# A change to a kernel

A Trainium2 kernel in raw Bass. Each change is traced through the code before it is run; then its result is given, and at the end why.

## The inputs

From the reference program:

~~~python
D_MODEL = 1024
BATCH = 1
SEQ = 1024
DEPTH = 1
DEC_BATCH = 8
DEC_SEQ = 16
PAST_LEN = 256
CHUNK = 64
N_MEM = 256
D_MIX = D_MODEL
D_RWKV = D_MIX // 2
RWKV_HEAD = 64
RWKV_HEADS = D_RWKV // RWKV_HEAD
W_LORA = 64
A_LORA = 64
G_LORA = 128
C_RWKV = 3 * D_RWKV + W_LORA + A_LORA + G_LORA
D_DIFF = D_MIX - D_RWKV
DIFF_HEADS = 4
DIFF_V = D_DIFF // DIFF_HEADS
DIFF_QK = DIFF_V // 2
C_DIFF_QK = DIFF_HEADS * 2 * DIFF_QK
C_DIFF = 2 * C_DIFF_QK + D_DIFF
C_IN = C_RWKV + C_DIFF
MEM_HEADS = 4
MEM_HEAD = D_MODEL // MEM_HEADS
N_GROUPS = 4
EXPERTS_PER_GROUP = 8
N_EXPERTS = N_GROUPS * EXPERTS_PER_GROUP
TOP_K = 2
D_EXPERT = D_MODEL // 2
MOE_BLOCK = 128
Q_BLOCK = 128
DEEPNORM_ALPHA = (2.0 * DEPTH) ** 0.25
DEEPNORM_BETA = (8.0 * DEPTH) ** -0.25
LN_EPS = 1e-5
RMS_EPS = 1e-5
RWKV_GN_EPS = 64e-5
NEG_INF = -1e30
kernel_name = 'hybrid_rwkv7_diffattn_hmoe_stream'
~~~

The reference program's inputs, by name, type and shape:

~~~text
x_prompt: float32 [1, 1024, 1024]
x_sample: float32 [8, 16, 1024]
mem_prompt: float32 [1, 256, 1024]
cache_diff_k: float32 [1, 8, 4, 256, 128]
cache_diff_v: float32 [1, 8, 4, 256, 128]
cache_mem_k: float32 [1, 8, 256, 1024]
cache_mem_v: float32 [1, 8, 256, 1024]
state_rwkv: float32 [1, 8, 8, 64, 64]
state_shift: float32 [1, 8, 1, 1792]
w_in: float32 [1, 1024, 3328]
rwkv_mu: float32 [1, 1792]
rwkv_w0: float32 [1, 512]
rwkv_w2: float32 [1, 64, 512]
rwkv_a0: float32 [1, 512]
rwkv_a2: float32 [1, 64, 512]
rwkv_g2: float32 [1, 128, 512]
rwkv_k_k: float32 [1, 512]
rwkv_k_a: float32 [1, 512]
rwkv_r_k: float32 [1, 8, 64]
rwkv_ln_w: float32 [1, 512]
rwkv_ln_b: float32 [1, 512]
diff_lq1: float32 [1, 64]
diff_lk1: float32 [1, 64]
diff_lq2: float32 [1, 64]
diff_lk2: float32 [1, 64]
diff_subln: float32 [1, 128]
w_out: float32 [1, 1024, 1024]
ln1_g: float32 [1, 1024]
ln1_b: float32 [1, 1024]
mem_wq: float32 [1, 1024, 1024]
mem_wk: float32 [1, 1024, 1024]
mem_wv: float32 [1, 1024, 1024]
mem_wo: float32 [1, 1024, 1024]
ln2_g: float32 [1, 1024]
ln2_b: float32 [1, 1024]
moe_w_group: float32 [1, 1024, 4]
moe_b_group: float32 [1, 4]
moe_w_expert: float32 [1, 1024, 32]
moe_b_expert: float32 [1, 32]
moe_w1: float32 [1, 32, 1024, 512]
moe_w3: float32 [1, 32, 1024, 512]
moe_w2: float32 [1, 32, 512, 1024]
ln3_g: float32 [1, 1024]
ln3_b: float32 [1, 1024]
~~~

## The kernel

This version passes the check below. Parts that the changes do not touch are left out, as marked.

~~~python
from contextlib import ExitStack
import concourse.bass as bass
from concourse import mybir
F32 = mybir.dt.float32
I32 = mybir.dt.int32
U32 = mybir.dt.uint32
ALU = mybir.AluOpType
ACT = mybir.ActivationFunctionType
AX = mybir.AxisListType
ds = bass.ds
P = 128
D = 1024
KT = D // P
SEQ = 1024
PT = SEQ // P
DB, DS = 8, 16
T = SEQ + DB * DS
NT = T // P
# ... lines 19 to 25 left out
N_MEM = 256
NEG = -1e30
LAM_INIT = 0.2
ALPHA = 2.0 ** 0.25
LN_EPS = 1e-5
HALF = 512
def attention_heads(nc, xT, mixT, ident, io):
    c = ExitStack()
    with c:
        def sb(name, shape, dt=F32):
            return c.enter_context(nc.sbuf_tensor(name, shape, dt))
        sems = []
        def sem(name):
            sems.append(c.enter_context(nc.semaphore(name)))
            return sems[-1]
        wh = sb("w_head", [P, KT, 3, P])
        qT = sb("qT", [P, T + DS])
# ... lines 43 to 47 left out
        S = sb("scores", [P, 2, 2, SEQ])
        at = sb("attn", [P, 2, SEQ])
# ... lines 50 to 81 left out
        def _(sp):
# ... lines 83 to 86 left out
            with sp.Fori(0, HEADS) as h:
                sp.wait_ge(proj_done, 1 + h)
                for n in range(3):
                    sp.dma_start(wh[:, :, n, :], io["w_in_diff"][:, :, n, ds(h * P, P)]).then_inc(w_in_, 16)
# ... lines 91 to 98 left out
                sp.dma_start(io["out_diff_k_prompt"][ds(h, 1), :, :].rearrange("o (t p) d -> p (o t) d", p=P),
                             ktok[:, 0:PT, :]).then_inc(kv_out, 16)
                sp.dma_start(io["out_diff_v_prompt"][ds(h, 1), :, :].rearrange("o (t p) d -> p (o t) d", p=P),
                             v[:, 0:PT, :]).then_inc(kv_out, 16)
                sp.dma_start(io["out_diff_k_sample"][ds(h, 1), :, :].rearrange("o p d -> p (o d)"),
                             ktok[:, PT, :]).then_inc(kv_out, 16)
                sp.dma_start(io["out_diff_v_sample"][ds(h, 1), :, :].rearrange("o p d -> p (o d)"),
                             v[:, PT, :]).then_inc(kv_out, 16)
# ... lines 107 to 158 left out
                def link(ins):
                    at_link[0] += 1
                    ins.then_inc(dvec, 1)
                    dve.wait_ge(dvec, CHAIN * h + SETUP + at_link[0])
# ... lines 163 to 204 left out
        def _(act):
# ... lines 206 to 208 left out
            with act.Fori(0, HEADS) as h:
# ... lines 210 to 216 left out
                for n in range(3):
                    nc.scalar.copy(qT[:, CH * n:CH * n + CH], bank()[:, 0:CH]).then_inc(pj_evac, 1)
# ... lines 219 to 248 left out
                dst = mixT[:, ds(4 + h, 1), SEQ:T].rearrange("p o (b i) -> p (o b) i", i=DS)
                nc.scalar.activation(dst, src, ACT.Copy, scale=sub[:, 0:1]).then_inc(pj_evac, 1)
# ... lines 251 to 345 left out
XW = 1 + SEQ + DB * (DS + 1)
TW = DB * (DS + 1)
DECAY = 0.6065306597126334
def rwkv_projection(nc, xT, pool_dmas, pa_d, io):
    with ExitStack() as c:
        def sb(name, shape, dt=F32):
            return c.enter_context(nc.sbuf_tensor(name, shape, dt))
        sems = []
        def sem(name):
            sems.append(c.enter_context(nc.semaphore(name)))
            return sems[-1]
# ... lines 357 to 380 left out
        def _(pool):
            nc.gpsimd.memset(row[:, :, 0:1], 0.0).then_inc(zero, 1)
            pool.dma_start(shift[:], io["shiftT"]).then_inc(s_in, 16)
            with pool.Fori(0, NB // 2) as i:
                for b in range(2):
                    pool.wait_ge(full, 1 + 6 * i)
                    pool.dma_start(w[:, b, :, :].rearrange("p k (o n) -> p k o n", o=1),
                                 io["w_in_rwkv"][:, :, ds(2 * i + b, 1), :]).then_inc(w_got[b], 16)
        @block.scalar
        def _(act):
            act.nop().then_inc(row_ready, 1)
            act.wait_ge(s_in, 16)
            with act.Fori(0, NB // 2) as i:
                for b in range(2):
                    act.wait_ge(row_out, 16 + 32 * i)
                    for q, (c0, n) in enumerate(GROUPS):
# ... lines 397 to 399 left out
                        else:
                            dst = row[:, b, 1 + SEQ:XW].rearrange("p (b i) -> p b i", i=DS + 1)
                            src = ps[:, 3 * b + q, 0:n].rearrange("p (b i) -> p b i", i=DS)
                            nc.scalar.copy(dst[:, :, 1:DS + 1], src).then_inc(copied, 1)
# ... lines 404 to 422 left out
def rwkv(nc, mixT, ident, pa_d, io):
    with ExitStack() as c:
        def sb(name, shape, dt=F32):
            return c.enter_context(nc.sbuf_tensor(name, shape, dt))
        sems = []
        def sem(name):
            sems.append(c.enter_context(nc.semaphore(name)))
            return sems[-1]
# ... lines 431 to 494 left out
        o_mm, o_copied = of_group("o_ready"), of_group("o_copied")
# ... lines 496 to 509 left out
        def first(t):
            return isinstance(t, int) and t == 0
# ... lines 512 to 515 left out
        def each_tile(eng, front, solve, tail):
            front(0, 0, 0)
            solve(0, 0, 0)
            with eng.Fori(0, (PT - 2) // 2) as i:
                solve(2 * i + 1, 1, 0)
                solve(2 * i + 2, 0, 0)
            solve(PT - 1, 1, 0)
            solve(PT, 0, 1)
            tail(PT, 0)
        @block.sync
        def _(sp):
# ... lines 527 to 535 left out
            with sp.Fori(0, PT) as t:
                sp.wait_ge(x_used, 1 + t)
                sp.dma_start(x[:, :, 0:P + 1], pa_d[:, :, ds(P * t, P + 1)]).then_inc(x_got, 16)
            sp.wait_ge(x_used, 1 + PT)
            sp.dma_start(x[:, :, :], pa_d[:, :, 1 + SEQ:XW]).then_inc(x_got, 16)
            for g in range(2):
                sp.wait_ge(st_new[g], 2 * PT)
            sp.dma_start(io["out_state_prompt"], St[:, 0, :, :]).then_inc(st_out, 16)
            for g in range(2):
                sp.wait_ge(st_new[g], 2 * PT + 2)
# ... lines 546 to 605 left out
        FCH, VCH, TCH = 21, 2, 11
        @block.vector
        def _(dve):
            def chain(signal, before):
                at = [0]
                def link(ins):
                    at[0] += 1
                    ins.then_inc(signal, 1)
                    dve.wait_ge(signal, before + at[0])
# ... lines 615 to 786 left out
            def front(t, u, sample):
                shift(t, sample)
                lora_sums(t)
                channel_values(t, u, sample)
# ... lines 791 to 797 left out
        def _(act):
# ... lines 799 to 820 left out
            def output(t):
                act.wait_ge(o_tr, t + 1)
                nc.scalar.copy(mixT[:, 0:4, ds(P * t, P)], g4(ps[:, 3, :])).then_inc(o_mix, 1)
# ... lines 824 to 832 left out
            def solve(t, u, sample):
# ... lines 834 to 858 left out
                if sample:
                    for g in range(2):
                        act.wait_ge(o_mm[g], t + 1)
# ... lines 862 to 865 left out
                else:
                    for g in range(2):
                        act.wait_ge(o_mm[g], t + 1)
# ... lines 869 to 871 left out
            def front(t, u, sample):
                lora_inputs(t, u)
                rates(t)
                norm_roots(t)
                token_values(t, u)
# ... lines 877 to 880 left out
            each_tile(act, front, solve, tail)
        @block.tensor
        def _(pe):
            def lora(t, u):
                pe.wait_ge(lora_in, t + 1)
                if not isinstance(t, int) or t > 1:
# ... lines 887 to 897 left out
            def turns(t, u):
                pe.wait_ge(ch_ready, t + 1)
                for n in range(4):
                    if n >= 2:
                        pe.wait_ge(tr_copied, 4 * t + n - 1)
                    for q in range(4):
                        src = (beta[:, u, q, :], kap[:, u, q, :], kr[:, u, q, 0, :], sh[:, 8 + q, :])[n]
                        mm = nc.tensor.transpose(ps[:, (7, 3)[n % 2], P * q:P * q + P], src, ident[:])
# ... lines 906 to 911 left out
            def turn_output(t):
                pe.wait_ge(o_fin, t + 1)
                for q in range(4):
                    mm = nc.tensor.transpose(ps[:, 3, P * q:P * q + P],
                                             o[:, 2 * q:2 * q + 2, :].rearrange("p h k -> p (h k)"), ident[:])
# ... lines 917 to 935 left out
            def solve(t, u, sample):
                pe.wait_ge(tr_copied, 4 * t + 4)
                for g in range(2):
                    if not first(t):
# ... lines 940 to 947 left out
                for g in range(2):
                    pe.wait_ge(x0[g], t + 1)
                    for h in range(4):
                        mm = nc.tensor.transpose(ps[:, 4 * g + 1, P * h:P * h + P], XT[:, g, h, :], ident[:])
                    mm.then_inc(x_mm[g], 1)
                level(t, 1, sample)
                if not first(t):
                    bonus_and_gate(t - 1, 1 - u)
                level(t, 2, sample)
                if not first(t):
# ... lines 958 to 999 left out
                if not sample:
# ... lines 1001 to 1008 left out
                    for g in range(2):
# ... lines 1010 to 1022 left out
                        mm.then_inc(o_mm[g], 1)
# ... lines 1024 to 1029 left out
                else:
                    for q in range(4):
# ... lines 1032 to 1034 left out
                        for hf in range(2):
# ... lines 1036 to 1044 left out
                            if h == 3:
                                mm.then_inc(o_mm[g], 1)
# ... lines 1047 to 1059 left out
                        pe.wait_ge(st_new[g], 2 * PT + q % 2 + 1)
            def front(t, u, sample):
                lora(t, u)
                norms(t)
                turns(t, u)
# ... lines 1065 to 1072 left out
            each_tile(pe, front, solve, tail)
    return sems
FFN = 512
EXPERTS = 32
# ... lines 1077 to 1081 left out
LOGITS = GROUPS4 + EXPERTS
MH = 4
MSCALE = 1.0 / 16.0
def mix_and_norm(nc, mixT, h1_d, io):
    with ExitStack() as c:
        def sb(name, shape, dt=F32):
            return c.enter_context(nc.sbuf_tensor(name, shape, dt))
        def sem(name):
            return c.enter_context(nc.semaphore(name))
        w = sb("w_out", [P, KT, D])
        g, b = sb("ln1_g", [P, D]), sb("ln1_b", [P, D])
        ms = sb("mix_tile", [P, 3, KT, P])
        x = sb("x_tile", [P, 3, D])
        r = sb("residual", [P, 3, D])
        st = sb("ln_stats", [P, 3, 16])
        bn = sb("bn_stats", [P, 2, 6])
        ps = c.enter_context(nc.psum_tensor("ps_mix", [P, 3, D], F32))
# ... lines 1099 to 1107 left out
        def _(sp):
# ... lines 1109 to 1111 left out
            sp.dma_start(g[:], io["ln1_g"].broadcast_to([P, D])).then_inc(cin, 16)
            sp.dma_start(b[:], io["ln1_b"].broadcast_to([P, D])).then_inc(cin, 16)
            with sp.Fori(0, 3) as i:
                for u in range(3):
                    sp.wait_ge(normed, 1 + 3 * i)
                    sp.dma_start(x[:, u, :], io["x"][ds(3 * P * i + P * u, P), :]).then_inc(x_got[u], 16)
                for u in range(3):
                    sp.wait_ge(h_ready, 3 * i + u + 1)
                    sp.dma_start(h1_d[ds(3 * P * i + P * u, P), :], r[:, u, :]).then_inc(stored[u], 16)
# ... lines 1121 to 1123 left out
        def _(pool):
            pool.wait_ge(cin, 32)
            with pool.Fori(0, 3) as i:
                for u in range(3):
                    pool.wait_ge(mm_done, 1 + 3 * i)
                    nc.gpsimd.tensor_copy(ms[:, u, :, :], mixT[:, :, ds(3 * P * i + P * u, P)]).then_inc(staged, 1)
# ... lines 1130 to 1135 left out
        def _(pe):
            pe.nop().then_inc(mm_done, 1)
            pe.wait_ge(w_got, 16)
            with pe.Fori(0, 3) as i:
                for u in range(3):
                    pe.wait_ge(staged, 3 * i + u + 1)
                    pe.wait_ge(normed, 1 + 3 * i)
                    for n in range(2):
                        for k in range(KT):
                            mm = nc.tensor.matmul(ps[:, u, HALF * n:HALF * n + HALF], ms[:, u, k, :],
                                                  w[:, k, HALF * n:HALF * n + HALF], start=k == 0, stop=k == KT - 1)
                    mm.then_inc(mm_done, 1)
        @block.scalar
        def _(act):
            with act.Fori(0, 3) as i:
# ... lines 1151 to 1154 left out
        def _(dve):
            dve.nop().then_inc(normed, 1)
            with dve.Fori(0, 3) as i:
                at = [0]
                def link(ins):
                    at[0] += 1
                    ins.then_inc(ch, 1)
                    dve.wait_ge(ch, 15 * i + at[0])
                for u in range(3):
                    dve.wait_ge(x_got[u], 16 * i + 16)
                    dve.wait_ge(mm_done, 1 + 3 * i + u + 1)
                    dve.wait_ge(stored[u], 16 * i + 16)
                    link(nc.vector.scalar_tensor_tensor(r[:, u, :], x[:, u, :], ALPHA, ps[:, u, :], ALU.mult, ALU.add))
                    for n in range(2):
                        ins = nc.vector.bn_stats(bn[:, n, :], r[:, u, HALF * n:HALF * n + HALF])
                    link(ins)
                    dve.nop().then_inc(aggr_begun, 1)
                    link(nc.vector.bn_aggr(st[:, u, 0:2], bn[:].rearrange("p n s -> p (n s)")))
                    link(nc.vector.tensor_scalar(st[:, u, 2:3], st[:, u, 1:2], LN_EPS, None, ALU.add))
                    dve.nop().then_inc(var, 1)
                    dve.wait_ge(root, 3 * i + u + 1)
                    link(nc.vector.reciprocal(st[:, u, 4:5], st[:, u, 3:4]))
                    nc.vector.tensor_scalar(r[:, u, :], r[:, u, :], st[:, u, 0:1], st[:, u, 4:5], ALU.subtract,
                                            ALU.mult).then_inc(normed, 1)
def memory_and_router(nc, ident, L, h1_d, h2_d, io):
    with ExitStack() as c:
        def sb(name, shape, dt=F32):
# ... lines 1182 to 1200 stand in the diff
        pT = c.enter_context(nc.psum_tensor("pT", [P, D], F32))
        pM = c.enter_context(nc.psum_tensor("pM", [P, D], F32))
        pS = c.enter_context(nc.psum_tensor("pS", [P, 2 * D], F32))
        kv_done, kv_copied, kv_out = sem("mem_product"), sem("mem_copied"), sem("mem_stored")
        kv_in, w_in_ = sem("mem_weights_in"), sem("attention_weights_in")
        with nc.Block() as block:
            @block.sync
            def _(sp):
                for k in range(4):
                    sp.dma_start(S[:, 512 * k:512 * k + 512].rearrange("p (a t) -> p a t", a=2),
                                 io["memT"][:, 2 * k:2 * k + 2, :]).then_inc(kv_in, 16)
                sp.dma_start(wq[:], io["mem_wk"]).then_inc(kv_in, 16)
                sp.dma_start(wo[:], io["mem_wv"]).then_inc(kv_in, 16)
                sp.dma_start(g[:], io["ln2_g"].broadcast_to([P, D])).then_inc(w_in_, 16)
                sp.dma_start(b[:], io["ln2_b"].broadcast_to([P, D])).then_inc(w_in_, 16)
                sp.dma_start(wr[:, :, 0:GROUPS4], io["w_group"]).then_inc(w_in_, 16)
                sp.dma_start(wr[:, :, GROUPS4:LOGITS], io["w_expert"]).then_inc(w_in_, 16)
                sp.wait_ge(kv_copied, 4)
                sp.dma_start(io["out_mem_k"], cv[:, 0, :, :]).then_inc(kv_out, 16)
# ... lines 1220 to 1222 left out
                sp.dma_start(wq[:], io["mem_wq"]).then_inc(w_in_, 16)
# ... lines 1224 to 1227 left out
            def _(pe):
                pe.wait_ge(kv_in, 96)
                mT = S[:].rearrange("p (k t) -> p k t", k=KT)
                for n in range(8):
                    wgt, m, h = (wq, wo)[n // 4], n // 2 % 2, n % 2
                    if n >= 2:
                        pe.wait_ge(kv_copied, n - 1)
                    for k in range(KT):
                        mm = nc.tensor.matmul(pM[:, HALF * (n % 2):HALF * (n % 2) + HALF], mT[:, k, P * m:P * m + P],
                                              wgt[:, k, HALF * h:HALF * h + HALF], start=k == 0, stop=k == KT - 1)
                    mm.then_inc(kv_done, 1)
                pe.wait_ge(kv_copied, 4)
                for n in range(4):
                    for j in range(4):
                        kt, m = (4 * n + j) // 2, j % 2
                        mm = nc.tensor.transpose(pS[:, HALF * n + P * j:HALF * n + P * j + P],
                                                 cv[:, 0, m, P * kt:P * kt + P], ident[:])
                    mm.then_inc(kv_done, 1)
            @block.scalar
            def _(act):
                for n in range(8):
                    m, h = n // 2 % 2, n % 2
                    act.wait_ge(kv_done, n + 1)
                    dst = (cv[:, 0, m, HALF * h:HALF * h + HALF], mv[:, m, HALF * h:HALF * h + HALF])[n // 4]
                    nc.scalar.copy(dst, pM[:, HALF * (n % 2):HALF * (n % 2) + HALF]).then_inc(kv_copied, 1)
                for n in range(4):
                    act.wait_ge(kv_done, 9 + n)
# ... lines 1255 to 1301 stand in the diff
                pool.wait_ge(normed, t + 1)
                nc.gpsimd.tensor_tensor(r[:], r[:], g[:], ALU.mult).then_inc(scaled, 1)
                pool.wait_ge(scaled, t + 1)
# ... lines 1305 to 1369 stand in the diff
                pe.wait_ge(o_c, t + 1)
                for n in range(2):
                    for k in range(KT):
# ... lines 1373 to 1390 stand in the diff
                for n in range(2):
# ... lines 1392 to 1429 stand in the diff
                link(nc.vector.tensor_reduce(st[:, 0, 0:parts], pS[:, 0:w].rearrange("p (h m) -> p h m", m=N_MEM),
                                             AX.X, ALU.max))
                link(nc.vector.tensor_scalar(st[:, 1, 0:parts], st[:, 0, 0:parts], -MSCALE, None, ALU.mult))
                dve.nop().then_inc(s_max, 1)
                dve.wait_ge(s_exp, t + 1)
                link(nc.vector.reciprocal(st[:, 0, 0:parts], st[:, 2, 0:parts]))
                for h in range(parts):
# ... lines 1437 to 1447 stand in the diff
                dve.nop().then_inc(aggr_begun, 1)
                link(nc.vector.bn_aggr(st[:, 3, 0:2], bn[:].rearrange("p n s -> p (n s)")))
                link(nc.vector.tensor_scalar(st[:, 3, 2:3], st[:, 3, 1:2], LN_EPS, None, ALU.add))
                dve.nop().then_inc(var, 1)
                dve.wait_ge(root, t + 1)
# ... lines 1453 to 1467 stand in the diff
            return c.enter_context(nc.sbuf_tensor(name, shape, dt))
        def sem(name):
            return c.enter_context(nc.semaphore(name))
        bias = sb("router_bias", [P, LOGITS])
        gl, eg = sb("group_logits", [P, NT, 4]), sb("group_hot", [P, NT, 4])
        gt, io4 = sb("group_tmp", [P, NT, 4]), sb("iota_4", [P, 4])
        el, tmp, pos = sb("expert_logits", [P, NT, EXPERTS]), sb("expert_tmp", [P, NT, EXPERTS]), sb(
            "positions", [P, NT, EXPERTS])
        oh = sb("expert_hot", [P, 2, NT, EXPERTS])
        both = sb("both_hot", [P, NT, EXPERTS])
        io32, ioi = sb("iota_32", [P, EXPERTS]), sb("iota_int", [P, MAX_BLOCKS + 2], I32)
        s = sb("route_scalars", [P, 10, NT])
        m2 = sb("slots_float", [P, 2, NT])
        upper, ones = sb("strict_upper", [P, P]), sb("all_ones", [P, P])
        cnt, cnti = sb("expert_counts", [P, 6, EXPERTS]), sb("expert_counts_int", [P, EXPERTS], I32)
        cmp_ = sb("block_compare", [P, MAX_BLOCKS + 2, EXPERTS])
        iob, be = sb("iota_blocks", [P, MAX_BLOCKS + 2]), sb("block_expert_float", [P, MAX_BLOCKS + 2])
        tok = sb("token_numbers", [P, NT], I32)
        pair = sb("slot_values", [P, 2, NT, 3], I32)
# ... lines 1487 to 1496 left out
        def _(sp):
            sp.dma_start(bias[:, 0:4], io["b_group"].broadcast_to([P, 4])).then_inc(b_in, 16)
            sp.dma_start(bias[:, 4:LOGITS], io["b_expert"].broadcast_to([P, EXPERTS])).then_inc(b_in, 16)
# ... lines 1500 to 1503 left out
        def _(pool):
            nc.gpsimd.iota(ioi[:], pattern=[[1, W]], base=0, channel_multiplier=0).then_inc(io_done, 1)
            nc.gpsimd.iota(tok[:], pattern=[[P, NT]], base=0, channel_multiplier=1).then_inc(io_done, 1)
# ... lines 1507 to 1516 left out
            for t in range(NT):
# ... lines 1518 to 1521 left out
            pool.wait_ge(scat, 16 * 2 * NT)
        @block.tensor
        def _(pe):
# ... lines 1525 to 1527 left out
            nc.tensor.matmul(pr[:, 0:NT * EXPERTS], upper[:], flat, start=True, stop=True)
            nc.tensor.matmul(pc[:, 0:NT * EXPERTS], ones[:], flat, start=True, stop=True).then_inc(ranks, 1)
# ... lines 1530 to 1535 left out
        def _(dve):
            n = [0]
            def link(ins):
                n[0] += 1
                ins.then_inc(ch, 1)
                dve.wait_ge(ch, n[0])
            V = nc.vector
            def across(vec, k):
                return vec.rearrange("p (t o) -> p t o", o=1).broadcast_to([P, NT, k])
            def over(row, k):
                return row.rearrange("p (o k) -> p o k", o=1).broadcast_to([P, NT, k])
# ... lines 1547 to 1558 left out
            link(V.tensor_tensor(gl[:], L[:, :, 0:4], over(bias[:, 0:4], 4), ALU.add))
            link(V.tensor_tensor(el[:], L[:, :, 4:LOGITS], over(bias[:, 4:LOGITS], EXPERTS), ALU.add))
            first_of_max(gl[:], eg[:], gt[:], io4[:], 4, s[:, 0, :], s[:, 1, :])
            link(V.tensor_tensor(gt[:], gl[:], across(s[:, 0, :], 4), ALU.subtract))
            hot8 = eg[:].rearrange("p t (g o) -> p (t g) o", o=1).broadcast_to([P, NT * 4, PER_GROUP])
# ... lines 1564 to 1582 left out
            link(V.tensor_copy(pos[:].rearrange("p t e -> p (t e)"), pr[:, 0:NT * EXPERTS]))
            link(V.tensor_copy(cnt[:, 0, :], pc[:, 0:EXPERTS]))
            for t in range(1, NT):
# ... lines 1586 to 1614 left out
def experts(nc, ident, rt, pool_dmas, h2_d, y_d, io):
    with ExitStack() as c:
        def sb(name, shape, dt=F32):
            return c.enter_context(nc.sbuf_tensor(name, shape, dt))
        def sem(name):
            return c.enter_context(nc.semaphore(name))
        w1, w3, w2 = sb("w1", [P, 2, KT, FFN]), sb("w3", [P, 2, KT, FFN]), sb("w2", [P, 2, FFN // P, D])
        tk, gt = sb("slots_to_gather", [P, 2, 3], I32), sb("slots_to_scatter", [P, 2, 3], I32)
        xg = sb("gathered", [P, 2, D])
        xT = sb("gathered_T", [P, 2, KT, P])
        sg, hb, hT = sb("sigmoid", [P, 2, FFN]), sb("hidden", [P, 2, FFN]), sb("hidden_T", [P, 2, FFN // P, P])
        y = sb("expert_out", [P, 2, D])
        pT = c.enter_context(nc.psum_tensor("pT2", [P, 2, HALF], F32))
# ... lines 1628 to 1635 left out
        turned, xT_c, h_mm, sig, hid, h_turned, hT_c, y_mm, y_c, ch = (sem(n) for n in (
# ... lines 1637 to 1640 left out
        def passes(eng):
            return eng.value_load(rt["pairs"][0:1, 0:1], min_val=1, max_val=(MAX_BLOCKS + 1) // 2)
        @block.sync
        def _(sp):
            with sp.Fori(0, passes(sp)) as i:
                for u in range(2):
                    e = sp.value_load(rt["block_expert"][0:1, ds(2 * i + u, 1)], min_val=0, max_val=EXPERTS - 1)
                    sp.wait_ge(h_mm, 2 * i + u + 1)
                    sp.dma_start(w1[:, u, :, :].rearrange("p k (o n) -> p o k n", o=1),
                                 io["moe_w1"][:, ds(e, 1), :, :]).then_inc(w13_in[u], 16)
                    sp.dma_start(w3[:, u, :, :].rearrange("p k (o n) -> p o k n", o=1),
                                 io["moe_w3"][:, ds(e, 1), :, :]).then_inc(w13_in[u], 16)
                    sp.wait_ge(y_mm, 2 * i + u + 1)
                    sp.dma_start(w2[:, u, :, :].rearrange("p k (o n) -> p o k n", o=1),
                                 io["moe_w2"][:, ds(e, 1), :, :]).then_inc(w2_in[u], 16)
                for u in range(2):
                    sp.wait_ge(y_free, 1 + 2 * i)
                    sp.dma_start(gt[:, u, :], io["slots"][ds(2 * P * i + P * u, P), :]).then_inc(gt_in[u], 16)
        @block.gpsimd
        def _(pool):
            def gather(i, u):
                pool.dma_start(tk[:, u, :], io["slots"][ds(2 * P * i + P * u, P), :]).then_inc(tk_in[u], 16)
                pool.wait_ge(tk_in[u], 16 * i + 16)
                pool.nop().then_inc(gather_begun, 1)
                nc.gpsimd.indirect_dma_start(
                    out=xg[:, u, :], out_offset=None, in_=h2_d,
# ... lines 1667 to 1671 left out
            with pool.Fori(0, n) as i:
# ... lines 1673 to 1689 left out
        def _(pe):
# ... lines 1691 to 1693 left out
            with pe.Fori(0, passes(pe)) as i:
                def hidden(u):
                    pe.wait_ge(xg_in[u], 16 * i + 16)
                    for z in range(2):
                        pe.wait_ge(xT_c, 1 + 4 * i + 2 * u + z)
                        for k in range(4):
                            c0 = P * (4 * z + k)
                            mm = nc.tensor.transpose(pT[:, 0, P * k:P * k + P], xg[:, u, c0:c0 + P], ident[:])
# ... lines 1702 to 1705 left out
                    for z, w in enumerate((w1, w3)):
                        for k in range(KT):
                            mm = nc.tensor.matmul(pH[:, u, z, :], xT[:, u, k, :], w[:, u, k, :], start=k == 0,
                                                  stop=k == KT - 1)
                    mm.then_inc(h_mm, 1)
                def output(u):
                    pe.wait_ge(hid, 1 + 2 * i + u + 1)
                    pe.wait_ge(hT_c, 1 + 2 * i + u)
                    for k in range(4):
                        mm = nc.tensor.transpose(pT[:, 1, P * k:P * k + P], hb[:, u, P * k:P * k + P], ident[:])
                    mm.then_inc(h_turned, 1)
                    pe.wait_ge(hT_c, 1 + 2 * i + u + 1)
                    pe.wait_ge(w2_in[u], 16 * i + 16)
                    pe.wait_ge(y_c, 1 + 2 * i + u)
                    for z in range(2):
                        for k in range(4):
                            mm = nc.tensor.matmul(pY[:, z, :], hT[:, u, k, :], w2[:, u, k, HALF * z:HALF * z + HALF],
# ... lines 1723 to 1729 left out
        def _(act):
            for s in (xT_c, hT_c):
                act.nop().then_inc(s, 1)
            with act.Fori(0, passes(act)) as i:
                def rows(u):
                    for z in range(2):
                        act.wait_ge(turned, 1 + 4 * i + 2 * u + z + 1)
                        nc.scalar.copy(xT[:, u, 4 * z:4 * z + 4, :].rearrange("p k t -> p (k t)"),
                                       pT[:, 0, :]).then_inc(xT_c, 1)
# ... lines 1739 to 1745 left out
                for u in range(2):
                    act.wait_ge(h_turned, 2 * i + u + 1)
                    nc.scalar.copy(hT[:, u, :, :].rearrange("p k t -> p (k t)"), pT[:, 1, :]).then_inc(hT_c, 1)
        @block.vector
        def _(dve):
            for s in (hid, y_c):
                dve.nop().then_inc(s, 1)
            with dve.Fori(0, passes(dve)) as i:
# ... lines 1754 to 1764 left out
def combine(nc, h2_d, y_d, io):
    with ExitStack() as c:
        def sb(name, shape, dt=F32):
            return c.enter_context(nc.sbuf_tensor(name, shape, dt))
        def sem(name):
            return c.enter_context(nc.semaphore(name))
        g, b = sb("ln3_g", [P, D]), sb("ln3_b", [P, D])
        h, r = sb("h2_rows", [P, 3, D]), sb("out_rows", [P, 3, D])
        ya = sb("expert_rows", [P, 3, 2, D])
        st, bn = sb("ln3_stats", [P, 3, 16]), sb("bn_stats3", [P, 2, 6])
        cin = sem("ln3_in")
        h_in = [sem(f"h2_in_{u}") for u in range(3)]
# ... lines 1777 to 1783 left out
        def _(sp):
            for u in range(3):
                sp.nop().then_inc(stored[u], 16)
            sp.dma_start(g[:], io["ln3_g"].broadcast_to([P, D])).then_inc(cin, 16)
            sp.dma_start(b[:], io["ln3_b"].broadcast_to([P, D])).then_inc(cin, 16)
            with sp.Fori(0, 3) as i:
                for u in range(3):
                    sp.wait_ge(normed, 1 + 3 * i)
                    sp.dma_start(h[:, u, :], h2_d[ds(3 * P * i + P * u, P), :]).then_inc(h_in[u], 16)
                    sp.dma_start(ya[:, u, :, :], y_d[ds(6 * P * i + 2 * P * u, 2 * P), :].rearrange(
                        "(p z) n -> p z n", z=2)).then_inc(y_in[u], 16)
                for u in range(3):
                    sp.wait_ge(ready, 3 * i + u + 1)
                    sp.dma_start(io["out_y"][ds(3 * P * i + P * u, P), :], r[:, u, :]).then_inc(stored[u], 16)
# ... lines 1798 to 1800 left out
        def _(act):
            with act.Fori(0, 3) as i:
# ... lines 1803 to 1806 left out
        def _(dve):
            dve.nop().then_inc(normed, 1)
            dve.wait_ge(cin, 32)
            with dve.Fori(0, 3) as i:
                at = [0]
                def link(ins):
                    at[0] += 1
                    ins.then_inc(ch, 1)
                    dve.wait_ge(ch, 24 * i + at[0])
                for u in range(3):
                    dve.wait_ge(h_in[u], 16 * i + 16)
# ... lines 1818 to 1836 left out
def setup(nc, xT, ident, io):
    with nc.semaphore("x_in") as x_in, nc.semaphore("zeroed") as zeroed, nc.semaphore("ident_made") as made:
        sems = [x_in, zeroed, made]
        with nc.Block() as block:
# ... lines 1841 to 1845 left out
            def _(pool):
                nc.gpsimd.memset(ident[:], 0.0).then_inc(zeroed, 1)
# ... lines 1848 to 1858 left out
def program(nc, io):
    with ExitStack() as c:
        ident = c.enter_context(nc.sbuf_tensor("ident", [P, P], F32))
        L = c.enter_context(nc.sbuf_tensor("router_logits", [P, NT, LOGITS], F32))
        rt = {
            "slot": c.enter_context(nc.sbuf_tensor("choice_slots", [P, 2, NT], I32)),
            "block_expert": c.enter_context(nc.sbuf_tensor("block_expert", [P, MAX_BLOCKS + 2], I32)),
            "pairs": c.enter_context(nc.sbuf_tensor("block_pairs", [P, 1], I32)),
# ... lines 1867 to 1870 left out
        with nc.sbuf_tensor("mixT", [P, KT, T], F32) as mixT:
            with nc.sbuf_tensor("xT", [P, KT, T], F32) as xT:
                sems = setup(nc, xT, ident, io)
                sems += attention_heads(nc, xT, mixT, ident, io)
                sems += rwkv_projection(nc, xT, pool_dmas, io["pa"], io)
            sems += rwkv(nc, mixT, ident, io["pa"], io)
# ... lines 1877 to 1882 left out
def kernel(**inputs):
# ... lines 1884 to 1888 left out
    arrays, io = {}, {}
# ... lines 1890 to 1892 left out
        io[name] = nc.dram_tensor("in_" + name, array.shape, mybir.dt.from_np(array.dtype), kind="ExternalInput").ap()
        return io[name]
    def take(name, shape):
        io[name] = nc.dram_tensor(name, shape, F32, kind="ExternalOutput").ap()
# ... lines 1897 to 1921 left out
        io[n] = rows(give(n, a[n][0]))
# ... lines 1923 to 1934 left out
    io["h1"] = nc.dram_tensor("h1_rows", (T, D), F32, kind="Internal").ap()
# ... lines 1936 to 1942 left out
        io[n] = io[n + "_rows"].rearrange("(m p) n -> p m n", p=P)
# ... lines 1944 to 1952 left out
    sample = lambda o: o.reshape(HEADS, DB, DS, P).transpose(1, 0, 2, 3)[None]
# ... lines 1954 to 1959 left out
~~~

## The check

Each version is built for the chip and then run in the instruction-level simulator with its race detector on. The run must end, and the outputs must be finite and agree with the reference within bounds. A version can fail by a data race, a semaphore race, a deadlock, NaN or inf, wrong values, a read of memory that it has not written, or a refusal by the build. The simulator fills memory that was never written with NaN and refuses most reads of bytes that still belong to an earlier tile.

## Change 1, to the kernel above

~~~diff
--- before.py
+++ after.py
@@ -1182,19 +1182,19 @@
             return c.enter_context(nc.sbuf_tensor(name, shape, dt))
         def sem(name):
             return c.enter_context(nc.semaphore(name))
+        BUFS = 4
         wq, wo = sb("mem_wq", [P, KT, D]), sb("mem_wo", [P, KT, D])
         mkT, mv = sb("mem_kT", [P, KT, N_MEM]), sb("mem_v", [P, 2, D])
         g, b = sb("ln2_g", [P, D]), sb("ln2_b", [P, D])
         wr = sb("w_router", [P, KT, LOGITS])
-        h1 = sb("h1", [P, D])
-        hT = sb("h_T", [P, KT, P])
-        q = sb("mem_q", [P, D])
+        h1 = sb("h1", [P, 2, D])
+        hT, rT = sb("h1_T", [P, KT, P]), sb("h2_T", [P, KT, P])
         qT = sb("mem_qT", [P, KT, P + DS])
         S = sb("mem_probs", [P, 2 * D])
         PT_ = sb("mem_probs_T", [P, 16, P])
         oT = sb("mem_oT", [P, KT, P])
         r = sb("h2", [P, D])
-        ck, cv = sb("cache_mem_kT", [P, 2, KT, N_MEM]), sb("cache_mem_v", [P, 2, 2, D])
+        ck, cv = sb("cache_mem_kT", [P, BUFS, KT, N_MEM]), sb("cache_mem_v", [P, BUFS, 2, D])
         st = sb("mem_stats", [P, 4, 8])
         bn = sb("bn_stats2", [P, 2, 6])
         zero = sb("zero_row", [1, D])
@@ -1255,47 +1255,61 @@
                     nc.scalar.copy(mkT[:, 2 * n:2 * n + 2, :].rearrange("p k t -> p (k t)"),
                                    pS[:, HALF * n:HALF * n + HALF]).then_inc(kv_copied, 1)
                 act.wait_ge(kv_copied, 12)
-        h_in, h_turned, hT_c = sem("h1_in"), sem("h_turned"), sem("h_T_copied")
-        q_mm, q_c, q_turned, qT_c = sem("q_product"), sem("q_copied"), sem("q_turned"), sem("qT_copied")
+        h_in = [sem("h1_in_even"), sem("h1_in_odd")]
+        h_turned, hT_c, r_turned, rT_c = sem("h1_turned"), sem("h1_T_copied"), sem("h2_turned"), sem("h2_T_copied")
+        q_mm, qT_c, h1_used = sem("q_product"), sem("qT_copied"), sem("h1_used")
         s_mm, s_max, s_exp, s_norm = sem("mem_scores"), sem("mem_max"), sem("mem_exp"), sem("mem_normed")
         p_turned, p_c, o_mm, o_c = sem("probs_turned"), sem("probs_T_copied"), sem("mem_o"), sem("mem_o_copied")
         y_mm, ch, var, root, h_out = sem("wo_product"), sem("dve_chain4"), sem("ln2_var"), sem("ln2_sqrt"), sem("h2_out")
         r_ready, lg_mm, lg_c, pad = sem("h2_ready"), sem("logits_ready"), sem("logits_copied"), sem("pads_zero")
         scaled, normed = sem("ln2_scaled"), sem("ln2_normed")
         aggr_begun = sem("ln2_aggregation_begun")
-        k_in = [sem("cache_k_in_0"), sem("cache_k_in_1")]
-        v_in = [sem("cache_v_in_0"), sem("cache_v_in_1")]
+        k_in = [sem(f"cache_k_in_{n}") for n in range(BUFS)]
+        v_in = [sem(f"cache_v_in_{n}") for n in range(BUFS)]
         block = c.enter_context(nc.Block())
-        VCH = 11
+        VCH = 8
+        def first(t):
+            return isinstance(t, int) and t == 0
+        def each_tile(eng, front, attend, router):
+            front(0, 0)
+            attend(0, 0, 0)
+            with eng.Fori(0, (PT - 2) // 2) as i:
+                attend(2 * i + 1, 1, 0)
+                attend(2 * i + 2, 0, 0)
+            attend(PT - 1, 1, 0)
+            attend(PT, 0, 1)
+            router(PT)
         @block.sync
         def _(sp):
-            sp.nop().then_inc(h_out, 16)
-            for n in range(2):
+            def load(t, u):
+                sp.dma_start(h1[:, u, :], h1_d[ds(P * t, P), :]).then_inc(h_in[u], 16)
+            def store(t):
+                sp.wait_ge(r_ready, t + 1)
+                sp.dma_start(h2_d[ds(P * t, P), :], r[:]).then_inc(h_out, 16)
+            def attend(t, u, sample):
+                if not first(t) and not sample:
+                    sp.wait_ge(h1_used, t)
+                    load(t + 1, 1 - u)
+                if not first(t):
+                    store(t - 1)
+                if sample:
+                    for s in range(BUFS, DB):
+                        sp.wait_ge(s_mm, PT + s - BUFS + 1)
+                        sp.dma_start(ck[:, s % BUFS, :, :], io["cache_mem_kT"][s]).then_inc(k_in[s % BUFS], 16)
+                    for s in range(BUFS, DB):
+                        sp.wait_ge(o_mm, PT + s - BUFS + 1)
+                        sp.dma_start(cv[:, s % BUFS, :, :], io["cache_mem_v"][s]).then_inc(v_in[s % BUFS], 16)
+            load(0, 0)
+            load(1, 1)
+            for n in range(BUFS):
                 sp.dma_start(ck[:, n, :, :], io["cache_mem_kT"][n]).then_inc(k_in[n], 16)
                 sp.dma_start(cv[:, n, :, :], io["cache_mem_v"][n]).then_inc(v_in[n], 16)
-            def load(t):
-                sp.wait_ge(r_ready, 1 + t)
-                sp.dma_start(h1[:], h1_d[ds(P * t, P), :]).then_inc(h_in, 16)
-            def store(t):
-                sp.wait_ge(r_ready, 1 + t + 1)
-                sp.dma_start(h2_d[ds(P * t, P), :], r[:]).then_inc(h_out, 16)
-            with sp.Fori(0, PT) as t:
-                load(t)
-                store(t)
-            load(PT)
-            for s in range(2, DB):
-                sp.wait_ge(s_mm, PT + s - 1)
-                sp.dma_start(ck[:, s % 2, :, :], io["cache_mem_kT"][s]).then_inc(k_in[s % 2], 16)
-            for s in range(2, DB):
-                sp.wait_ge(o_mm, PT + s - 1)
-                sp.dma_start(cv[:, s % 2, :, :], io["cache_mem_v"][s]).then_inc(v_in[s % 2], 16)
-            store(PT)
+            each_tile(sp, lambda t, u: None, attend, store)
             sp.wait_ge(pad, 2)
             sp.dma_start(h2_d[T:T + 1, :], zero[:]).then_inc(h_out, 16)
-            sp.wait_ge(h_out, 16 * (NT + 2))
+            sp.wait_ge(h_out, 16 * (NT + 1))
         @block.gpsimd
         def _(pool):
-            pool.nop().then_inc(r_ready, 1)
             nc.gpsimd.memset(qT[:, :, P:P + DS], 0.0).then_inc(pad, 1)
             nc.gpsimd.memset(zero[:], 0.0).then_inc(pad, 1)
             with pool.Fori(0, NT) as t:
@@ -1305,65 +1319,90 @@
                 nc.gpsimd.tensor_tensor(r[:], r[:], b[:], ALU.add).then_inc(r_ready, 1)
         @block.tensor
         def _(pe):
-            def tile(t, sample):
-                pe.wait_ge(h_in, 16 * t + 16)
+            def turn_h1(t, u):
+                pe.wait_ge(h_in[u], 8 * (t - u) + 16)
+                if not first(t):
+                    if not isinstance(t, int) or t > 1:
+                        pe.wait_ge(p_c, t - 1)
                 for k in range(KT):
-                    mm = nc.tensor.transpose(pT[:, P * k:P * k + P], h1[:, P * k:P * k + P], ident[:])
+                    mm = nc.tensor.transpose(pT[:, P * k:P * k + P], h1[:, u, P * k:P * k + P], ident[:])
                 mm.then_inc(h_turned, 1)
-                pe.wait_ge(hT_c, 2 * t + 1)
-                for n in range(2):
+            def queries(t):
+                pe.wait_ge(hT_c, t + 1)
+                if not isinstance(t, int) or t > 1:
+                    pe.wait_ge(lg_c, t - 1)
+                for cb in range(KT):
                     for k in range(KT):
-                        mm = nc.tensor.matmul(pM[:, HALF * n:HALF * n + HALF], hT[:, k, :],
-                                              wq[:, k, HALF * n:HALF * n + HALF], start=k == 0, stop=k == KT - 1)
+                        mm = nc.tensor.matmul(pS[:, D + P * cb:D + P * cb + P], wq[:, k, P * cb:P * cb + P],
+                                              hT[:, k, :], start=k == 0, stop=k == KT - 1)
                 mm.then_inc(q_mm, 1)
-                pe.wait_ge(q_c, t + 1)
+            def turn_h2(t):
+                pe.wait_ge(r_ready, t + 1)
                 for k in range(KT):
-                    mm = nc.tensor.transpose(pT[:, P * k:P * k + P], q[:, P * k:P * k + P], ident[:])
-                mm.then_inc(q_turned, 1)
+                    mm = nc.tensor.transpose(pM[:, P * k:P * k + P], r[:, P * k:P * k + P], ident[:])
+                mm.then_inc(r_turned, 1)
+            def logits(t):
+                pe.wait_ge(rT_c, t + 1)
+                for k in range(KT):
+                    mm = nc.tensor.matmul(pS[:, D:D + LOGITS], rT[:, k, :], wr[:, k, :], start=k == 0,
+                                          stop=k == KT - 1)
+                mm.then_inc(lg_mm, 1)
+            def front(t, u):
+                turn_h1(t, u)
+                queries(t)
+            def attend(t, u, sample):
                 pe.wait_ge(qT_c, t + 1)
+                if not first(t):
+                    pe.wait_ge(h1_used, t)
                 if not sample:
                     for h in range(MH):
                         for k in range(2):
                             mm = nc.tensor.matmul(pS[:, N_MEM * h:N_MEM * h + N_MEM], qT[:, 2 * h + k, 0:P],
                                                   mkT[:, 2 * h + k, :], start=k == 0, stop=k == 1)
                     mm.then_inc(s_mm, 1)
-                    pe.wait_ge(s_norm, t + 1)
-                    for n in range(2):
-                        for j in range(4):
-                            mm = nc.tensor.transpose(pT[:, HALF * n + P * j:HALF * n + P * j + P],
-                                                     S[:, HALF * n + P * j:HALF * n + P * j + P], ident[:])
+                    turn_h1(t + 1, 1 - u)
+                    queries(t + 1)
+                else:
+                    pe.wait_ge(pad, 1)
+                    pe.wait_ge(lg_c, t - 1)
+                    for s in range(DB):
+                        pe.wait_ge(k_in[s % BUFS], 16 * (s // BUFS) + 16)
+                        for h in range(MH):
+                            for k in range(2):
+                                mm = nc.tensor.matmul(pS[32 * h:32 * h + 32, N_MEM * s:N_MEM * s + N_MEM],
+                                                      qT[:, 2 * h + k, DS * s:DS * s + 32],
+                                                      ck[:, s % BUFS, 2 * h + k, :], start=k == 0, stop=k == 1)
+                        mm.then_inc(s_mm, 1)
+                if not first(t):
+                    turn_h2(t - 1)
+                pe.wait_ge(s_norm, t + 1)
+                if not sample:
+                    pe.wait_ge(hT_c, t + 2)
+                for n in range(2 if sample else 1):
+                    if n:
+                        pe.wait_ge(p_c, t + 1)
+                    for j in range(8):
+                        mm = nc.tensor.transpose(pT[:, P * j:P * j + P], S[:, P * (8 * n + j):P * (8 * n + j) + P],
+                                                 ident[:])
                     mm.then_inc(p_turned, 1)
-                    pe.wait_ge(p_c, t + 1)
+                if not first(t):
+                    if not sample:
+                        pe.wait_ge(qT_c, t + 2)
+                    logits(t - 1)
+                pe.wait_ge(p_c, t + 2 if sample else t + 1)
+                if not sample:
                     for cb in range(KT):
                         for k in range(2):
                             mm = nc.tensor.matmul(pM[:, P * cb:P * cb + P], mv[:, k, P * cb:P * cb + P],
                                                   PT_[:, 2 * (cb // 2) + k, :], start=k == 0, stop=k == 1)
                     mm.then_inc(o_mm, 1)
                 else:
-                    pe.wait_ge(pad, 1)
                     for s in range(DB):
-                        pe.wait_ge(k_in[s % 2], 16 * (s // 2) + 16)
-                        for h in range(MH):
-                            for k in range(2):
-                                mm = nc.tensor.matmul(pS[32 * h:32 * h + 32, N_MEM * s:N_MEM * s + N_MEM],
-                                                      qT[:, 2 * h + k, DS * s:DS * s + 32],
-                                                      ck[:, s % 2, 2 * h + k, :], start=k == 0, stop=k == 1)
-                        mm.then_inc(s_mm, 1)
-                    pe.wait_ge(s_norm, t + 1)
-                    for n in range(2):
-                        if n:
-                            pe.wait_ge(p_c, t + 1)
-                        for j in range(8):
-                            mm = nc.tensor.transpose(pT[:, P * j:P * j + P],
-                                                     S[:, P * (8 * n + j):P * (8 * n + j) + P], ident[:])
-                        mm.then_inc(p_turned, 1)
-                    pe.wait_ge(p_c, t + 2)
-                    for s in range(DB):
-                        pe.wait_ge(v_in[s % 2], 16 * (s // 2) + 16)
+                        pe.wait_ge(v_in[s % BUFS], 16 * (s // BUFS) + 16)
                         for cb in range(KT):
                             for k in range(2):
                                 mm = nc.tensor.matmul(pM[:, P * cb + DS * s:P * cb + DS * s + DS],
-                                                      cv[:, s % 2, k, P * cb:P * cb + P],
+                                                      cv[:, s % BUFS, k, P * cb:P * cb + P],
                                                       PT_[:, 2 * s + k, 32 * (cb // 2):32 * (cb // 2) + DS],
                                                       start=k == 0, stop=k == 1)
                         mm.then_inc(o_mm, 1)
@@ -1373,18 +1412,11 @@
                         mm = nc.tensor.matmul(pS[:, HALF * n:HALF * n + HALF], oT[:, k, :],
                                               wo[:, k, HALF * n:HALF * n + HALF], start=k == 0, stop=k == KT - 1)
                 mm.then_inc(y_mm, 1)
-                pe.wait_ge(r_ready, 1 + t + 1)
-                for k in range(KT):
-                    mm = nc.tensor.transpose(pT[:, P * k:P * k + P], r[:, P * k:P * k + P], ident[:])
-                mm.then_inc(h_turned, 1)
-                pe.wait_ge(hT_c, 2 * t + 2)
-                for k in range(KT):
-                    mm = nc.tensor.matmul(pM[:, 0:LOGITS], hT[:, k, :], wr[:, k, :], start=k == 0, stop=k == KT - 1)
-                mm.then_inc(lg_mm, 1)
-                pe.wait_ge(lg_c, t + 1)
-            with pe.Fori(0, PT) as t:
-                tile(t, 0)
-            tile(PT, 1)
+            def router(t):
+                turn_h2(t)
+                pe.wait_ge(lg_c, t)
+                logits(t)
+            each_tile(pe, front, attend, router)
         @block.scalar
         def _(act):
             def copy_T(dst, src):
@@ -1392,38 +1424,49 @@
                     ins = nc.scalar.copy(dst[:, 4 * n:4 * n + 4, 0:P],
                                          src[:, HALF * n:HALF * n + HALF].rearrange("p (k t) -> p k t", k=4))
                 return ins
-            def tile(t, sample):
-                act.wait_ge(h_turned, 2 * t + 1)
+            def turned_h1(t):
+                act.wait_ge(h_turned, t + 1)
                 copy_T(hT, pT).then_inc(hT_c, 1)
-                act.wait_ge(q_turned, t + 1)
-                copy_T(qT, pT).then_inc(qT_c, 1)
+            def queries(t):
+                act.wait_ge(q_mm, t + 1)
+                copy_T(qT, pS[:, D:2 * D]).then_inc(qT_c, 1)
+            def turned_h2(t):
+                act.wait_ge(r_turned, t + 1)
+                copy_T(rT, pM).then_inc(rT_c, 1)
+            def front(t, u):
+                turned_h1(t)
+                queries(t)
+            def attend(t, u, sample):
+                parts = DB if sample else MH
                 act.wait_ge(s_max, t + 1)
-                parts = DB if sample else MH
                 for h in range(parts):
                     ins = nc.scalar.activation(S[:, N_MEM * h:N_MEM * h + N_MEM], pS[:, N_MEM * h:N_MEM * h + N_MEM],
                                                ACT.Exp, bias=st[:, 1, h:h + 1], scale=MSCALE,
                                                accum_out=st[:, 2, h:h + 1])
                 ins.then_inc(s_exp, 1)
+                if not sample:
+                    turned_h1(t + 1)
+                    queries(t + 1)
+                if not first(t):
+                    turned_h2(t - 1)
                 for n in range(2 if sample else 1):
                     act.wait_ge(p_turned, t + n + 1)
                     copy_T(PT_[:, 8 * n:8 * n + 8, :], pT).then_inc(p_c, 1)
                 act.wait_ge(var, t + 1)
                 nc.scalar.activation(st[:, 3, 3:4], st[:, 3, 2:3], ACT.Sqrt).then_inc(root, 1)
-                act.wait_ge(h_turned, 2 * t + 2)
-                copy_T(hT, pT).then_inc(hT_c, 1)
-            with act.Fori(0, PT) as t:
-                tile(t, 0)
-            tile(PT, 1)
+            each_tile(act, front, attend, turned_h2)
         @block.vector
         def _(dve):
-            def tile(t, sample):
+            def router(t):
+                dve.wait_ge(lg_mm, t + 1)
+                dst = L[:, ds(t, 1), :].rearrange("p o e -> p (o e)")
+                nc.vector.tensor_copy(dst, pS[:, D:D + LOGITS]).then_inc(lg_c, 1)
+            def attend(t, u, sample):
                 at = [0]
                 def link(ins):
                     at[0] += 1
                     ins.then_inc(ch, 1)
                     dve.wait_ge(ch, VCH * t + at[0])
-                dve.wait_ge(q_mm, t + 1)
-                nc.vector.tensor_copy(q[:], pM[:]).then_inc(q_c, 1)
                 parts = DB if sample else MH
                 w = N_MEM * parts
                 dve.wait_ge(s_mm, t + parts if sample else t + 1)
@@ -1437,11 +1480,15 @@
                     ins = nc.vector.tensor_scalar(S[:, N_MEM * h:N_MEM * h + N_MEM], S[:, N_MEM * h:N_MEM * h + N_MEM],
                                                   st[:, 0, h:h + 1], None, ALU.mult)
                 ins.then_inc(s_norm, 1)
+                if not first(t):
+                    router(t - 1)
                 dve.wait_ge(o_mm, t + DB if sample else t + 1)
                 nc.vector.tensor_copy(oT[:].rearrange("p k t -> p (k t)"), pM[:]).then_inc(o_c, 1)
                 dve.wait_ge(y_mm, t + 1)
-                dve.wait_ge(h_out, 16 * t + 16)
-                link(nc.vector.scalar_tensor_tensor(r[:], h1[:], ALPHA, pS[:, 0:D], ALU.mult, ALU.add))
+                if not first(t):
+                    dve.wait_ge(h_out, 16 * t)
+                link(nc.vector.scalar_tensor_tensor(r[:], h1[:, u, :], ALPHA, pS[:, 0:D], ALU.mult, ALU.add))
+                dve.nop().then_inc(h1_used, 1)
                 for n in range(2):
                     ins = nc.vector.bn_stats(bn[:, n, :], r[:, HALF * n:HALF * n + HALF])
                 link(ins)
@@ -1453,15 +1500,8 @@
                 link(nc.vector.reciprocal(st[:, 3, 4:5], st[:, 3, 3:4]))
                 nc.vector.tensor_scalar(r[:], r[:], st[:, 3, 0:1], st[:, 3, 4:5], ALU.subtract,
                                         ALU.mult).then_inc(normed, 1)
-                dve.wait_ge(lg_mm, t + 1)
-                while at[0] < VCH - 1:
-                    link(dve.nop())
-                dst = L[:, ds(t, 1), :].rearrange("p o e -> p (o e)") if not sample else L[:, PT, :]
-                link(nc.vector.tensor_copy(dst, pM[:, 0:LOGITS]))
-                dve.nop().then_inc(lg_c, 1)
-            with dve.Fori(0, PT) as t:
-                tile(t, 0)
-            tile(PT, 1)
+                assert at[0] == VCH
+            each_tile(dve, lambda t, u: None, attend, router)
 def route(nc, L, rt, pool_dmas, io):
     with ExitStack() as c:
         def sb(name, shape, dt=F32):
~~~

### Trace

1. Hunks in order.
 - Allocations: `BUFS = 4`; `h1` gains two slots, `q` goes, `rT` is new, `ck` and `cv` go from 2 slots to 4.
 - Semaphores: `h_in` becomes two; `r_turned`, `rT_c`, `h1_used` are new; `q_c` and `q_turned` go; `VCH` 11 to 8; `each_tile` pipelines the tiles.
 - Sync: `load(0,0)`, `load(1,1)`, four cache slots, the start nops on `h_out` and `r_ready` removed.
 - PE: `turn_h1`, `queries` (into `pS[:, D:2D]`), `turn_h2` (into `pM`), `logits` (into `pS[:, D:D+LOGITS]`), with tile t+1's front placed inside `attend(t)`.
 - ACT and DVE: the same reordering; `router(t - 1)` sits inside DVE's `attend(t)`.

2. Does SBUF still hold it? In bytes per partition: `wq`+`wo` 65536, `mkT` 8192, `mv` 8192, `g`+`b` 8192, `wr` 1152, `h1` 8192, `hT`+`rT` 8192, `qT` 4608, `S` 8192, `PT_` 8192, `oT` 4096, `r` 4096, `ck` 32768, `cv` 32768, `st` 128, `bn` 48, `zero` 4096. That is 206640. `ident` 512 and `L` 1296 bring 208448, and the small `rt` tensors a few hundred more. The Trainium skill's SBUF page gives about 208 KiB usable, 212992 bytes, so about 4 KiB remain. Whether `mixT` is still live at this call is in left-out lines.

3. `VCH = 8`: links in DVE's `attend` are the reduce, the negated max, a reciprocal, `scalar_tensor_tensor`, `bn_stats`, `bn_aggr`, the epsilon add and a reciprocal. That is 8, so `assert at[0] == VCH` holds.

4. `h1` slots. `turn_h1` waits `8 * (t - u) + 16`: t=0 gives 16, t=1 (u=1) 16, t=2 32, t=3 32, t=8 80. Slot 0 receives tiles 0, 2, 4, 6, 8, five loads, 80. The load of t+1 waits `h1_used >= t`, raised after tile t-1's linked `scalar_tensor_tensor` has read the slot. The counts agree.

5. `h_out`: DVE waits `16 * t` before rewriting `r`, and stores 0..t-1 give exactly that. At the end, nine stores and the zero row make 160 = `16 * (NT + 1)`. `r_ready` without its start nop is waited as `t + 1` by sync and PE, matching pool's increment per tile.

6. Is the query product laid out right? `wq` blocks are stationary and `hT` moving, so partitions hold query features and columns hold tokens, which is what `qT` needs. Each group of 8 finishes before the next start flag in its bank, so clearing the bank's written-bits costs nothing.

7. PE, tile 0. `turn_h1(0,0)` waits `h_in[0] >= 16`; `queries(0)` waits `hT_c >= 1` and skips `lg_c`, since t is the integer 0. ACT copies `hT` then `qT`, so `qT_c` = 1. `attend(0)`: scores, `s_mm` = 1; `turn_h1(1,1)` with `h_in[1] >= 16`; `queries(1)` waits `hT_c >= 2` and skips `lg_c`, since t is the integer 1. ACT passes `s_max >= 1`, does the exponentials, copies `hT` again (`hT_c` = 2), then `qT` (`qT_c` = 2). PE takes `s_norm >= 1`, transposes into `pT`, waits `p_c >= 1`, runs the value product, waits `o_c`, runs `wo`, and raises `y_mm` to 1. No `logits` is issued, because `first(t)` is true. DVE finishes with `h1_used` = 1 and `normed` = 1; pool gives `r_ready` = 1. Are the banks shared safely here? `pT` is rewritten only after `hT_c >= 2`, and the next scores into `pS[:, 0:D]` wait `h1_used >= 1`, after DVE's read. Nothing races in this tile.

8. PE, `attend(1)`, first body of the `Fori`, i=0. `qT_c >= 2` and `h1_used >= 1` hold; scores give `s_mm` = 2. `turn_h1(2, 0)`: `h_in[0] >= 32` comes from sync's load of tile 2 after `h1_used >= 1`; `p_c >= 1` holds. So `h_turned` = 3. Then `queries(2)`, whose t is `2 * i + 2`, not an int: after `hT_c >= 3` it runs `pe.wait_ge(lg_c, t - 1)`, which at i=0 is `lg_c >= 1`.

9. Who raises `lg_c` to 1? The only increment is DVE's `nc.vector.tensor_copy(dst, pS[:, D:D + LOGITS]).then_inc(lg_c, 1)` in `router`. No start nop raises it. The first call is `router(0)` in DVE's `attend(1)`, behind `dve.wait_ge(lg_mm, t + 1)`, that is `lg_mm >= 1`. `lg_mm` is raised only by PE's `logits`, and the first is `logits(t - 1)` in PE's `attend(1)`, which stands after `queries(t + 1)` in the same body. PE is therefore waiting for a copy of logits that it has yet to compute.

10. Could another engine break the cycle? ACT, in `attend(1)`, raises `hT_c` to 3 and then sits in `queries(2)` at `q_mm >= 3`, which PE owes. DVE gets `s_exp >= 2`, raises `s_norm` to 2 and stops at `lg_mm >= 1`. Sync issues `load(2, 0)` and `store(0)`, then waits `h1_used >= 2`, behind DVE. Pool waits `normed >= 2`. Could PE skip past its wait to `logits(0)`? The PSUM page says matmuls start in program order, and the early pull it allows the PE is of weight loads only. Nothing escapes.

11. Is the constant off against its neighbours? Inside `attend(t)`, before `logits(t - 1)`, only logits 0..t-2 exist, so `lg_c` can be at most t-1. The sample branch waits `lg_c` at `t - 1` with t=8, i.e. 7, which is attainable. `queries(t + 1)` asks for t, one too many. In `turn_h1(t + 1)`, by contrast, `p_c >= t` is attainable, since `attend(t-1)` has supplied it.

12. Remaining places, briefly. Cache slots: s=4 waits `s_mm >= 9`, the count after s=0 used slot 0, and PE waits `16 * (s // BUFS) + 16` = 32; all K loads are issued before the V loads, so sync does not block itself. `turn_h2` writes `pM` after `o_c` of the tile before. These come after the stall anyway.

13. Weighing: tile 0 runs clean and the space fits on the printed lines. In the first looped tile PE holds at `lg_c >= 1`, DVE at `lg_mm >= 1`, ACT at `q_mm >= 3`, on every schedule. The forecast is a deadlock in the second tile.

Verdict before the run: it deadlocks (chance of passing: 3 in 100).

### Result

The version deadlocked.

~~~text
DeadlockException: Deadlock detected!
simulate(): machine quiescent with 44 timeline(s) still parked — deadlock:
  core 0 I-6047: parked on SemWait { wait: SyncWait { sync_type: semaphore, id: 111, ant_name: Some("ln2_normed"), wait_mode: sem_ge_reg, wait_value: None, wait_reg: Some("Pool_tmp_6044") }, receive_overhead_ns: 35 }
  core 0 I-6294: parked on SemWait { wait: SyncWait { sync_type: semaphore, id: 254, ant_name: Some("logits_copied"), wait_mode: sem_ge_reg, wait_value: None, wait_reg: Some("PE_tmp_6265") }, receive_overhead_ns: 29 }
[cut]
~~~

## Trying a fix

Steps 8 to 11 found this fault. The message, cut after two of 44 timelines, parks `PE_tmp_6265` on `logits_copied` (id 254), the `lg_c` wait in `queries`, and `Pool_tmp_6044` on `ln2_normed` (id 111), downstream of it. The repair tried here asks for t - 2, including `queries(PT)`.

~~~diff
--- before.py
+++ after.py
@@ -1331,5 +1331,5 @@
                 pe.wait_ge(hT_c, t + 1)
                 if not isinstance(t, int) or t > 1:
-                    pe.wait_ge(lg_c, t - 1)
+                    pe.wait_ge(lg_c, t - 2)
                 for cb in range(KT):
                     for k in range(KT):
~~~

Inside `attend(t)`, `queries(t + 1)` now asks for `lg_c >= t - 1`, which `router(t - 2)` supplies in DVE's previous tile. That copy is the last reader of `pS[:, D:D + LOGITS]` before the queries overwrite it, so the lower count leaves no race. The first looped wait becomes zero and passes. The sample and final waits of 7 and 8 stay attainable. The risk left is a second fault that the early stall hid, such as one in a left-out line; the printed counts show none. Chance of passing: 88 in 100.

The patched version passed the check.

The run confirms that the lower count ends the deadlock, and the check found no second fault behind it; the patched version was not run on a chip. The patch cures the fault: PE still waits until `router(t - 2)` has copied the logits that `queries(t + 1)` overwrites. It adds no order beyond that and keeps the pipelining. The sample branch's `lg_c` wait and the one in `router` are attainable and need no mending.

## Why change 1 failed

A wait cannot need an increment that depends on later work of the same in-order queue; the rule comes from the code. Before the change, PE's `pe.wait_ge(lg_c, t + 1)` stood at the end of `tile`, after that tile's logits product, and so kept the next tile's queries off `pM` until the logits had been copied.

A chip would hang too: the Trainium skill's page on hangs lists unsatisfiable semaphore waits.

The trace in hindsight. The forecast was right. Steps 8 to 10 decided it, and step 11 gave the arithmetic that the repair needed.

Step 7 is false in "`pT` is rewritten only after `hT_c >= 2`": `turn_h1(1, 1)` already rewrites it after `hT_c >= 1`, waited in `queries(0)`; only the probability transposes wait for 2. The outcome is untouched. Step 1 lists the start nop on `r_ready` under Sync; the diff removes `pool.nop().then_inc(r_ready, 1)` from Pool's block.

Step 2 left the life of `mixT` to left-out lines; the run got as far as simulation, so space did not stop the build. Step 12's cache reloads come after the stall in the failing version; the patched version keeps them and passes.

To carry over. When software pipelining moves the next tile's work ahead of the current tile's in one engine's queue, count, at each wait, how many increments that queue has already made possible, and check the first looped trip.
